# A change to a kernel

A Trainium2 kernel in raw Bass. Each change is traced through the code before it is run; then its result is given, and at the end why.

## The inputs

From the reference program:

~~~python
D_MODEL = 1024
BATCH = 1
SEQ = 256
DEPTH = 2
GRID_W = 64
CTX_LEN = 256
N_BRANCH = 3
BRANCH_W = 1024
Q_BLOCK = 128
EPS = 1e-6
ROPE_BASE = 10000.0
NEG_INF = -1e30
MLA_HEADS = 8
MLA_NOPE = 64
MLA_ROPE = 32
MLA_V = 128
MLA_Q_RANK = 384
MLA_KV_RANK = 256
DIFF_HEADS = 8
DIFF_HD = 64
DIFF_V = 2 * DIFF_HD
SWA_HEADS = 16
SWA_KV_HEADS = 4
SWA_GROUP = SWA_HEADS // SWA_KV_HEADS
SWA_HD = 64
WINDOW = 128
IN_SPLITS = (MLA_Q_RANK, MLA_KV_RANK, MLA_ROPE,
             DIFF_HEADS * 2 * DIFF_HD, DIFF_HEADS * 2 * DIFF_HD, DIFF_HEADS * DIFF_V,
             SWA_HEADS * SWA_HD, SWA_KV_HEADS * SWA_HD, SWA_KV_HEADS * SWA_HD,
             N_BRANCH * BRANCH_W, N_BRANCH * D_MODEL)
D_IN = sum(IN_SPLITS)
DEPTH_2 = 4
N_MIXERS = 3
CHUNK = 128
A_WIDTH = 2 * D_MODEL
A_GROUPS = 8
A_GROUP_DIM = A_WIDTH // A_GROUPS
HEAD_DIM = 128
B_HEADS = D_MODEL // HEAD_DIM
B_PATTERNS = ((128, 1), (512, 4), (2048, 16))
N_B_GROUPS = len(B_PATTERNS)
B_WIDTH = B_HEADS * HEAD_DIM
def setup_inputs(seed=0):
    out = dict(first_inputs(seed))
    for name, value in second_inputs(seed + 1).items():
        if name != "x":
            out[name + "_2"] = value
    return out
def setup_inputs(seed=0):
    import zlib
    import numpy as np
    out = dict(_drawn_inputs(seed))
    spreads = {}
    factors = {'b_mod': 3.304,
     'norm_g': 3.666,
     'mla_q_norm': 8.0,
     'mla_kv_norm': 8.0,
     'diff_subln': 6.383,
     'swa_sink': 8.0,
     'b_q_gain_2': 5.345,
     'b_k_gain_2': 6.35}
    for name, (base, spread) in spreads.items():
        noise = np.random.default_rng([zlib.crc32(name.encode()), seed]).standard_normal(out[name].shape)
        drawn = base * np.exp(spread * noise) if base else spread * noise
        out[name] = __import__('jax').numpy.asarray(drawn.astype(out[name].dtype))
    for name, factor in factors.items():
        out[name] = (out[name] * factor).astype(out[name].dtype)
    return out
~~~

## The kernel

This version passes the check below. Parts that the changes do not touch are left out, as marked.

~~~python
import math
from contextlib import ExitStack
import concourse.bass as bass
import numpy as np
from concourse import mybir
F32 = mybir.dt.float32
F32R = mybir.dt.float32r
ALU = mybir.AluOpType
ACT = mybir.ActivationFunctionType
AX_X = mybir.AxisListType.X
P = 128
D = 1024
KD = D // P
# ... lines 14 to 21 left out
SH, SG, SD = 16, 4, 64
OFF_QC, OFF_KV, OFF_DQ, OFF_DK, OFF_DV = 0, 384, 672, 1696, 2720
OFF_SQ, OFF_SKV, OFF_Z, OFF_GM = 3744, 4768, 5280, 8352
# ... lines 25 to 29 left out
PART_SLOTS = 4
KT = 2
# ... lines 32 to 35 left out
PT_SLOTS = {0: 3, 1: 3, 2: 4}
# ... lines 37 to 63 left out
    def up(self, name, key=None):
        self.count[name] = self.count.get(name, 0) + 1
        self.seen[name, key] = (name, self.count[name])
        return self.sem(name), 1
# ... lines 68 to 71 left out
    def at(self, name, key=None):
        if not self.known:
            return self.sem(name), 1
        other, value = self.known[name, key]
        if other == "emptied":
            return self.emptied(value)
        return self.sem(other), value
# ... lines 79 to 90 left out
    def empties(self, key):
        return self.sem(f"bank{self.bank(key)[0]}_emptied"), 1
class Unit:
    def __init__(self, kind, key, tiles, left, src, rows, col, width, **more):
        self.kind, self.key, self.tiles, self.left, self.width = kind, key, tiles, left, width
        kt = rows // P
        self.chunks = [(src, k, min(KT, kt - k), col, width) for k in range(0, kt, KT)]
        self.kt = kt
        self.more = more
        self.at = []
        self.riders = []
        self.pfirst = self.plast = None
def plan():
# ... lines 104 to 106 left out
    def gemm(*args, **more):
        return place(Unit(*args, **more))
    riding = [(sums, m) for sums in (modulation_unit(*lj) for lj in SUMMED) for m in range(D // (P * KT))]
    def place(u):
        u.pfirst = len(to_split)
        for n, chunk in enumerate(u.chunks):
            u.at.append(len(chunks))
            if u.kind != "mod":
                to_split.append(len(chunks))
            chunks.append(chunk)
            if u.key in CARRIERS and n % 2:
                sums, m = riding.pop(0)
                sums.at.append(len(chunks))
                u.riders.append((n, sums, m))
                chunks.append(sums.chunks[m])
        u.plast = len(to_split) - 1
        steps.append(("gemm", u, None))
        if u.riders and u.riders[-1][2] == len(u.riders[-1][1].chunks) - 1:
            steps.append(("modulation",) + u.riders[-1][1].key[1:])
        return u
# ... lines 127 to 131 left out
    for l in (0, 1):
        qt = ALL_TILES if l == 0 else LAT_TILES
        w_in = ("w_in", l)
# ... lines 135 to 170 left out
        gemm("z", ("z", l, 0, 0), qt, ("h", l), w_in, D, OFF_Z, 512, j=0, l=l, r=0, head=(l, 0, qt))
        with_turn(pend.pop(0))
        def finish(r):
            if r:
                gemm("z", ("z", l, r, 0), qt, ("h", l), w_in, D, OFF_Z + D * r, 512, j=0, l=l, r=r, tail=(l, r, qt))
            gemm("z", ("z", l, r, 1), qt, ("h", l), w_in, D, OFF_Z + D * r + 512, 512, j=1, l=l, r=r,
                 tail=None if r else (l, r, qt))
            for j in range(2):
                if r == 2 and j == 1:
# ... lines 180 to 192 stand in the diff
        for name, col, tiles in (("dq", OFF_DQ, qt), ("dk", OFF_DK, ALL_TILES)):
            for j in range(2):
                pend.append(gemm("rope", (name, l, j), tiles, ("h", l), w_in, D, col + 512 * j, 512, j=j, name=name))
                if len(pend) > 1:
                    with_turn(pend.pop(0))
        for j in range(2):
            if j:
                steps.append(("attend_first", l, 1, qt))
            gemm("value", ("dv", l, j), ALL_TILES, ("h", l), w_in, D, OFF_DV + 512 * j, 512, j=j,
# ... lines 202 to 300 left out
VALUE = {0: MV, 1: 2 * DHD, 2: SD}
# ... lines 302 to 311 left out
def program(nc, dram, out, known):
    ctx = ExitStack()
    with ctx:
        S = Signals(nc, ctx, known)
# ... lines 316 to 318 left out
        def place(name, shape, dt=F32, at=None):
            size = 4 * int(np.prod(shape[1:]))
            where = top[0] if at is None else at
            if at is None:
                top[0] += (size + 31) // 32 * 32
            return nc.alloc_sbuf_tensor_at(name, shape, dt, offset=where)
        X_AT = top[0]
        X = place("x", [P, 4, D])
        H_AT = top[0]
        HH = place("h_high", [P, KD, 512], F32R)
        HL = place("h_low", [P, KD, 512], F32R)
        RAW = place("w_raw", [P, RAW_SLOTS, KT, 512])
        WH_AT = top[0]
        WH = place("w_high_part", [P, PART_SLOTS, KT, 512], F32R)
        WL = place("w_low_part", [P, PART_SLOTS, KT, 512], F32R)
# ... lines 334 to 336 left out
        MODROW = PTS[:, 1024:1280]
        RT = place("rope_tmp", [P, 512])
        R = top[0]
        K16 = 16384
# ... lines 341 to 349 left out
        KL_Y = place("k_low_by_y", [P, 4, 512], F32R, at=R + 3 * K16)
        KL_ACC = place("k_low_by_acc", [P, 4, 512], F32R, at=R + 4 * K16)
        KL_K = place("k_low_by_k", [P, 4, 512], F32R, at=R + K16 + K16 // 2)
        V = place("v", [P, 4, D], at=R + 2 * K16)
        WINDOW = V[:, 0:2, 256:768]
        PTS_V = V[:, 2, 256:768]
# ... lines 356 to 361 stand in the diff
        CH = place("c_high", [P, 5, 512], F32R, at=R + 3 * K16)
# ... lines 363 to 368 stand in the diff
        SUMS_V = place("mod_sums_by_v", [P, 2, 512], at=R + 2 * K16 + 3 * K16 // 4)
        AH = place("acc_high", [P, KD, 512], F32R, at=H_AT + K16)
        AL = place("acc_low", [P, KD, 512], F32R, at=R + 3 * K16)
        JUNK4 = place("update_junk", [P, 4, D], at=R)
        JUNK = place("squares_junk", [P, 2, D], at=R)
        U = place("a_u", [P, 2, 2048], at=R)
        VV = place("a_v", [P, 2, 2048], at=R + K16)
        WIDEH = place("wide_high", [P, 16, 256], F32R, at=R + 2 * K16)
# ... lines 377 to 379 left out
        WST = place("a_ws_turned", [P, 8, P], at=R + 4 * K16 + 12288)
        QTB = place("b_q_turned", [P, NBG, BH, 256], at=R)
        KTB = place("b_k_turned", [P, NBG, BH, 256], at=R + 24576)
# ... lines 383 to 387 left out
        XC = place("c_x", [P, 2, 2048], at=R)
        YC = place("c_y", [P, 2, 2048], at=R + K16)
        MT = place("c_pool_matrix", [P, 4, 384], at=R + 4 * K16)
        IDENT = place("ident", [P, P])
# ... lines 392 to 399 left out
        COND = place("cond", [P, KD, 2])
# ... lines 401 to 423 left out
        banks = [ctx.enter_context(nc.psum_tensor(f"bank{b}", [P, 512], F32)) for b in range(8)]
# ... lines 425 to 433 left out
        def turned_at(r, n):
            slot = n % PT_SLOTS[r]
# ... lines 436 to 479 left out
        def left_high_low(left, k, t):
# ... lines 481 to 489 left out
            if left[0] == "pool":
                return WIDEH[:, 4 * left[1] + k, c:c + P], WIDEL[:, 4 * left[1] + k, c:c + P]
            s = slice(P * t, P * t + P)
            if left[0] == "c":
                return CH[:, k, s], CL[:, k, s]
            if left[0] == "ckv":
                return CH[:, 3 + k, s], CL[:, 3 + k, s]
# ... lines 497 to 502 stand in the diff
            if left[0] == "h" and left[1] < 2:
                return S.at("spare_read", ("turn", "h", left[1], k))
            if left[0] == "h":
                return S.emptied(("turn", "h2", left[1] - 2, k // 2))
            if left[0] == "c":
                return S.emptied(("turn", "c", left[1], k))
            if left[0] == "ckv":
# ... lines 510 to 515 stand in the diff
                return S.emptied(("turn", "by", k // 2))
            if left[0] == "wide":
                return S.emptied(("turn", "wide", left[1], k // 2))
            return S.emptied(("turn", "pool", 2 * left[1] + k // 2))
        def gate(l, s, j):
            if l:
# ... lines 522 to 546 left out
        acc_spill = nc.dram_tensor("acc_spill", [P, 4 * D], F32, kind="Internal").ap()
        block = ctx.enter_context(nc.Block())
        @block.sync
        def _(sp):
            def rows(name, src, at, count, which):
                sp.dma_start(ROWS[at:at + count, which, :], src).then_inc(S.sem("cond_landed"), 16)
            def weights(c):
# ... lines 554 to 557 left out
                _, _, kt, _, width = chunks[c]
                raw, (landed, _) = landing(c)
                sp.dma_start(raw[:, 0:kt, 0:width], chunk_src(c)).then_inc(landed, 16)
# ... lines 561 to 574 left out
        def _(pool):
            nc.gpsimd.memset(ONES[:, :], 1.0).then_inc(*S.up("ones"))
            def load(dst, src, name):
                pool.dma_start(dst, src).then_inc(S.sem(name), 16)
            def rows(name, src, at, count, which):
                load(ROWS[at:at + count, which, :], src, "rows_landed")
            def mix_maps(l, qt):
# ... lines 582 to 587 left out
                for n, (t, h) in enumerate(todo):
# ... lines 589 to 593 left out
                    nc.gpsimd.tensor_tensor(p0, p0, p1, ALU.add).then_inc(*S.up("maps_mixed", (l, t, h)))
                    S.same("probs", (l, 1, t, h), "maps_mixed")
            def sliding(l, qt):
                for t in qt:
                    for g in range(2):
# ... lines 599 to 603 left out
                        nc.gpsimd.tensor_tensor(ES[:, t % 2, hs], SINK[:, l, hs], NM[:, first:first + 8, 0],
                                                ALU.add).then_inc(*S.up("sink_moved", (l, t, g)))
# ... lines 606 to 625 left out
            for n in range(2):
                load(CSH[:, n, :, :], dram["k_rope_hd"][n].rearrange("(t p) f -> p t f", p=P), "tables_landed")
                load(CSB[:, n, :, :], dram["k_rope_b"][n].rearrange("(t p) f -> p t f", p=P), "tables_landed")
            for l in range(2):
                for n, name in enumerate(("diff_lq1", "diff_lk1", "diff_lq2", "diff_lk2")):
                    load(LAMV[:, l, n, :], dram[name][l:l + 1, :].to_broadcast([P, 64]), "small_landed")
                load(SINK[:, l, :], dram["swa_sink"][l:l + 1, :].to_broadcast([P, SH]), "small_landed")
            for t in ALL_TILES:
                for j in range(2):
                    pool.wait_ge(*S.emptied((("t", 0, 0, j), t)))
            load(acc_spill, ACC[:, :, :].rearrange("p t d -> p (t d)"), "acc_saved")
            mix_maps(0, ALL_TILES)
            for m in range(2):
                pool.wait_ge(*S.filled(("s", 0, 1, ALL_TILES[-1], DH - 1, m)))
            pool.wait_ge(S.sem("acc_saved"), 16)
            load(ACC[:, :, :].rearrange("p t d -> p (t d)"), acc_spill, "acc_back")
            load_window(0, ALL_TILES)
            sliding(0, ALL_TILES)
            for h in (SH - 2, SH - 1):
                pool.wait_ge(*S.filled(("s", 0, 2, ALL_TILES[-1], h, 0)))
            for t in ALL_TILES:
                x = dram["ctx"] if t in CTX_TILES else dram["x"]
                load(X[:, t, :], x[0, P * (t % 2):P * (t % 2) + P, :], f"x{t}_back")
            mix_maps(1, LAT_TILES)
            load_window(1, LAT_TILES)
# ... lines 651 to 662 left out
            pool.wait_ge(*S.filled(("turn", "acc", 1, KD - 1)))
# ... lines 664 to 677 left out
        def _(pe):
# ... lines 679 to 694 left out
            def once(event):
                sem, value = event
                if (str(sem), value) not in waited:
                    waited.add((str(sem), value))
# ... lines 699 to 702 left out
            def gemm(u, turned):
# ... lines 704 to 718 left out
                for n, (src, k0, kt, col, width) in enumerate(u.chunks):
# ... lines 720 to 733 left out
                    if u.more.get("tail") and n == 3 and u.more["r"] == 2:
                        turn_out(u.more["l"], u.more["tail"][2][-1], 1)
                    c = u.at[n]
                    pe.wait_ge(*S.at("w_low", c))
                    slot = part_of[c] % PART_SLOTS
                    for t in u.tiles:
                        if n == 0:
                            open_banks[t] = take("wide", (u.key, t))
                        b = open_banks[t]
# ... lines 743 to 750 stand in the diff
                            mm = pe.matmul(o, low, wh, start=False, stop=(k == u.kt - 1))
                        if n == len(u.chunks) - 1:
                            mm.then_inc(*fills(b))
                            if t == u.tiles[-1]:
                                S.same("w_used", c, f"bank{b}_filled")
                        elif t == u.tiles[-1]:
                            mm.then_inc(*S.up("w_used", c))
                if turned and not turns_inside(u):
                    turn_qk(turned)
            def ride(u, n, pool="out"):
# ... lines 761 to 770 left out
                for kk in range(KT):
                    for half in range(2):
                        a = 32 * (2 * kk + half)
                        mm = pe.matmul(banks[b][a:a + 2, 0:256], COND[:, k0 + kk, :],
                                       raw[:, kk, 256 * half:256 * half + 256], start=(n == 0), stop=last)
                if last:
                    mm.then_inc(*fills(b))
                    S.same("w_used", c, f"bank{b}_filled")
                else:
                    mm.then_inc(*S.up("w_used", c))
            def turn(key, parts, pool="turn", after=()):
# ... lines 782 to 784 left out
                for src, col in parts:
                    p, m = src.shape
                    mm = pe.transpose(banks[b][0:m, col:col + p], src, IDENT[0:p, 0:p])
                mm.then_inc(*fills(b))
# ... lines 789 to 808 left out
            def sum_up(l, j):
# ... lines 810 to 812 left out
                for f in range(4):
                    for s in summed_sides(l, j):
                        mm = pe.matmul(banks[b][:, 2 * f + s:2 * f + s + 1], mod_sums(l, j)[:, s, P * f:P * f + P],
                                       ONES[:, 0:1], start=True, stop=True)
                mm.then_inc(*fills(b))
            def select(l, j, pool):
# ... lines 819 to 821 left out
                for f in range(4):
                    mm = pe.matmul(banks[b][:, 2 * f:2 * f + 2], MODROW[0:98, P * (f % 2):P * (f % 2) + P],
                                   SEL[0:98, f // 2, :], start=True, stop=True)
                mm.then_inc(*fills(b))
# ... lines 826 to 846 left out
            def turn_qk(u):
                width, pieces = qk_parts(u)
# ... lines 849 to 864 left out
            def attend(l, r, qt, start=FIRST, stop=None):
                todo = items(l, r, qt)
                width = VALUE[r]
                for i in range(start, stop or len(todo)):
# ... lines 869 to 902 left out
                    if r < 2 and i >= PV_LAG:
# ... lines 904 to 914 left out
                        for n, kt in enumerate(kts):
                            mm = pe.matmul(banks[open_bank][:, width * gn:width * gn + width],
                                           pt[:, P * n:P * n + P], V[:, kt, vcol:vcol + width],
                                           start=(n == 0), stop=(n == len(kts) - 1))
                        if gn == GROUP[r] - 1:
                            mm.then_inc(*fills(open_bank))
                            S.same("pt_used", (l, r, n_item), f"bank{open_bank}_filled")
                        else:
                            mm.then_inc(*S.up("pt_used", (l, r, n_item)))
            def pair_values(l, todo, n):
# ... lines 925 to 934 left out
                for k, kt in enumerate(kts):
                    for m in range(2):
                        mm = pe.matmul(banks[b][64 * m:64 * m + 64, cols], V[:, kt, vcol:vcol + SD],
                                       turned_at(2, n + m)[:, P * k:P * k + P],
                                       start=(k == 0), stop=(k == len(kts) - 1))
                if h % 8 == 6:
                    mm.then_inc(*fills(b))
                    for m in range(2):
                        S.same("pt_used", (l, 2, n + m), f"bank{b}_filled")
                else:
                    mm.then_inc(*S.up("pt_used", (l, 2, n)))
# ... lines 946 to 951 left out
            def head_norm(l, qt):
                pass
            def turn_y(l, r, qt):
                for half in range(2):
                    turn_late(1 + half, [(("turn", "y", l, r, k), [(Y[:, t, P * k:P * k + P], P * t) for t in qt],
# ... lines 957 to 962 stand in the diff
            def gates(l, kinds):
                for s in kinds:
                    for j in range(2):
                        pe.wait_ge(*S.at("diag", (l, s, j)))
                        once(S.at("ones"))
                        b = take("out", ("gate", l, s, j))
                        n = 2 * s + j
                        pe.matmul(banks[b][:, :], ONES[:, :], stage(n), start=True, stop=True).then_inc(*fills(b))
# ... lines 971 to 982 left out
            def a_mix(i, j):
# ... lines 984 to 987 left out
                for t in LAT_TILES:
                    for g in range(0, 8, 2):
                        b = take("turn4", ("mix", i, t, g))
                        for q in range(2):
                            mm = pe.matmul(banks[b][:, 256 * q:256 * q + 256], WST[:, g + q, :],
                                           VV[:, t - 2, 256 * (g + q):256 * (g + q) + 256], start=True, stop=True)
                        mm.then_inc(*fills(b))
# ... lines 995 to 1006 left out
            def b_scores(i, t, h):
# ... lines 1008 to 1010 left out
                for g in range(NBG):
                    if g == 2 and t == 3:
                        mm.then_inc(*fills(b))
                        b = take(pool, ("bs", t, h, 1))
                    o = banks[b][:, nk * g:nk * g + nk] if not (g == 2 and t == 3) else banks[b][:, 0:nk]
                    mm = pe.matmul(o, QTB[:, g, h, P * (t - 2):P * (t - 2) + P], KTB[:, g, h, 0:nk],
                                   start=True, stop=True)
                mm.then_inc(*fills(b))
# ... lines 1019 to 1025 left out
            def b_attend():
                todo = [(t, h) for t in LAT_TILES for h in range(BH)]
                open_bank = None
                for i in range(FIRST, len(todo) + B_LAG + 1):
# ... lines 1030 to 1039 left out
                    if i > B_LAG:
# ... lines 1041 to 1052 left out
                        for q in range(3 * n):
                            mm = pe.matmul(banks[open_bank][:, P * (h % 4):P * (h % 4) + P], pt[:, P * q:P * q + P],
                                           VB[:, q // n, q % n, P * h:P * h + P],
                                           start=(q == 0), stop=(q == 3 * n - 1))
                        if h % 4 == 3:
                            mm.then_inc(*fills(open_bank))
                            S.same("b_pt_used", n_item, f"bank{open_bank}_filled")
                        else:
                            mm.then_inc(*S.up("b_pt_used", n_item))
# ... lines 1062 to 1068 left out
            def c_pool(q):
# ... lines 1070 to 1072 left out
                for h in range(2):
                    b = take("turn4", ("turn", "pool", 2 * q + h))
                    for n in range(2):
# ... lines 1076 to 1079 left out
                        mm = pe.matmul(o[:, P:256], XC[:, 1, c:c + P], MT[:, q, 256:384], start=False, stop=True)
                    mm.then_inc(*fills(b))
# ... lines 1082 to 1095 left out
        def _(act):
# ... lines 1097 to 1106 left out
            def link(ins):
                ins.then_inc(*S.up("scalar_step"))
                act.wait_ge(*S.nth("scalar_step", S.count["scalar_step"]))
            def prepare(upto):
                while prepared[0] < min(upto, len(to_split)):
                    n = prepared[0]
                    c = to_split[n]
                    _, _, kt, _, width = chunks[c]
# ... lines 1115 to 1117 left out
                    nc.scalar.activation(WH[:, n % PART_SLOTS, 0:kt, 0:width], raw[:, 0:kt, 0:width],
                                         ACT.Copy).then_inc(*S.up("w_high", c))
# ... lines 1120 to 1126 left out
            def gemm(u, turned):
                if turned and turns_inside(u):
                    prepare(u.plast + PART_SLOTS - 1)
                    turn_qk(turned)
                    turned = None
                if u.kind == "mod":
                    if u.key[2] == 3:
                        prepare(1)
                    take_modulation(u.key)
                    if u.key[2] == 3:
                        prepare(2)
                    return
                prepare(u.plast + PART_SLOTS)
                for n, t in enumerate(u.tiles):
                    take_out(u, t)
                    if turned:
                        turn_piece(turned, n)
                if turned:
                    for n in range(len(u.tiles), len(turned.tiles)):
                        turn_piece(turned, n)
                if u.key in before_norm:
                    prepare(u.plast + PART_SLOTS + 1)
                if u.key[0] == "z" and u.key[2:] == (0, 0):
                    load_table(ACT.Exp)
# ... lines 1151 to 1156 left out
            def x_scale(u, t):
                if u.left[0] != "h" or u.left[1] < 2:
                    return {}
                if ("rstd", u.left[1]) not in known_rstd:
                    known_rstd.add(("rstd", u.left[1]))
                    act.wait_ge(*S.at("rstd", u.left[1]))
                return {"scale": RSTD[:, t - 2:t - 1]}
            def take_out(u, t):
                w = u.width
                for key in ((u.key, t),):
# ... lines 1167 to 1214 left out
                    elif u.kind == "value":
                        j = u.more["j"]
                        nc.scalar.copy(V[:, t, 512 * j:512 * j + w], src[:, 0:w]).then_inc(*S.empties(key))
                    elif u.kind == "z" and u.key[2:] == (0, 0):
                        nc.scalar.activation(ACC[:, t, 0:512], src[:, :],
                                             ACT.Sigmoid).then_inc(*S.up("z_sigmoid", key))
                    elif u.kind in ("z", "a_z"):
# ... lines 1222 to 1230 stand in the diff
                                             **x_scale(u, t)).then_inc(*S.up("a_v_out", key))
                        nc.scalar.activation(take_spare(), src[:, :], ACT.Square,
                                             accum_out=STAT[:, 0, 4 * (t - 2) + j:4 * (t - 2) + j + 1], **x_scale(u, t)
                                             ).then_inc(*S.empties(key))
                    elif u.kind == "a_u":
                        j = u.more["j"]
# ... lines 1237 to 1252 left out
                    elif u.kind == "b_z":
                        j = u.more["j"]
                        nc.scalar.activation(YB[:, t - 2, 512 * j:512 * j + 512], src[:, :],
                                             ACT.Sigmoid, **x_scale(u, t)).then_inc(*S.up("b_sigmoid", key))
# ... lines 1257 to 1260 left out
                    elif u.kind == "c_z":
                        j = u.more["j"]
                        nc.scalar.activation(YC[:, t - 2, 512 * j:512 * j + 512], src[:, :],
                                             ACT.Sigmoid, **x_scale(u, t)).then_inc(*S.up("c_sigmoid", key))
# ... lines 1265 to 1268 left out
            def condition():
# ... lines 1270 to 1272 left out
                nc.scalar.activation(SIGC[:, :, :], src, ACT.Sigmoid).then_inc(*S.empties("cond"))
# ... lines 1274 to 1305 left out
            def turn_h(l, half):
                for k in range(KD) if half else ():
# ... lines 1308 to 1319 left out
                    nc.scalar.activation(HH[:, k, :], dst, ACT.Copy).then_inc(*S.up("turned_high", key))
            def split_h(which):
                for k in which:
# ... lines 1323 to 1326 left out
                    if k % 4 != 2:
# ... lines 1328 to 1333 left out
                        if k % 4 == 0:
                            last.then_inc(*S.up("turned_high", key))
# ... lines 1336 to 1338 left out
                    nc.scalar.activation(HH[:, k, :], dst, ACT.Copy).then_inc(*S.up("turned_high", key))
                    if k > 4:
                        prepare(k - 3)
            def high(key, dst, src, scale=None):
# ... lines 1343 to 1347 left out
                ins.then_inc(*S.up("turned_high", key))
# ... lines 1349 to 1383 left out
            def turn_piece(u, n):
                width, pieces = qk_parts(u)
                for t in u.tiles[n:n + 1]:
# ... lines 1387 to 1397 left out
                    nc.scalar.activation(hi, src, ACT.Copy, scale=scale or 1.0).then_inc(*S.up("turned_high", key))
# ... lines 1399 to 1466 left out
            def turn_y(l, r, qt):
                a = P * qt[0]
                for k in range(KD):
                    if k == 4:
                        prepare(by_key[("gm", l, r, 1)].pfirst + 1 + PART_SLOTS)
                    key = ("turn", "y", l, r, k)
                    col = VEC["subln"] + l
                    high(key, YH[:, k, a:512], ps(key)[:, a:512], scale=VCOL[:, col:col + 1] if r == 1 else None)
            def turn_acc(l, qt, half):
                if half == 0:
                    prepare(by_key[("t", l, 2, 1)].pfirst + 1 + PART_SLOTS)
# ... lines 1478 to 1483 stand in the diff
                for i in range(FIRST):
                    b_exponential(i, LAT_TILES[0], i)
            def b_exponential(i, t, h):
                nk = NBG * P * (t - 1)
                pr = STG[:, 768 * (i % 4):768 * (i % 4) + nk]
# ... lines 1489 to 1515 left out
            def turn_wide(i, q):
                for h in range(2):
                    k = 4 * q + 2 * h
                    key = ("turn", "wide", i, k // 2)
                    if i == 2:
# ... lines 1521 to 1525 left out
                        last.then_inc(*S.up("turned_high", key))
# ... lines 1527 to 1574 left out
        def _(dve):
# ... lines 1576 to 1581 left out
            def link(ins):
                ins.then_inc(*S.up("vector_step"))
                dve.wait_ge(*S.nth("vector_step", S.count["vector_step"]))
            def prepare(upto):
                while prepared[0] < min(upto, len(to_split)):
                    c = to_split[prepared[0]]
                    _, _, kt, _, width = chunks[c]
# ... lines 1589 to 1593 left out
                    v.tensor_tensor(WL[:, s, 0:kt, 0:width], raw[:, 0:kt, 0:width],
                                    WH[:, s, 0:kt, 0:width].bitcast(F32), ALU.subtract).then_inc(*S.up("w_low", c))
# ... lines 1596 to 1598 left out
            def add_modulation(c, sums, m):
# ... lines 1600 to 1610 left out
                for kk in range(KT):
                    k = KT * m + kk
                    for s in sides:
# ... lines 1614 to 1616 left out
                        else:
                            dve.wait_ge(*S.at("mod_step", (l, j, s, k - 1)))
                            ins = v.scalar_tensor_tensor(out=part, in0=raw[:, kk, :], scalar=scale, in1=part,
# ... lines 1620 to 1624 left out
            def low(key, dst, src, hi, scale=None):
                dve.wait_ge(*S.at("turned_high", key))
                if scale is None:
                    ins = v.tensor_tensor(dst, src, hi.bitcast(F32), ALU.subtract)
                else:
                    ins = v.scalar_tensor_tensor(out=dst, in0=src, scalar=scale, in1=hi.bitcast(F32),
                                                 op0=ALU.mult, op1=ALU.subtract)
                ins.then_inc(*S.empties(key))
            def rope(dst, src, n, width, cos, sin, after_last_read=None):
# ... lines 1634 to 1640 left out
                ins = v.tensor_tensor(dst, src, cosb, ALU.mult)
# ... lines 1642 to 1647 left out
            def gemm(u, turned):
                if turned and turns_inside(u):
                    prepare(u.plast + PART_SLOTS - 1)
                    turn_qk(turned)
                    turned = None
                if u.kind == "mod":
                    return
                prepare(u.plast + PART_SLOTS)
                for n, t in enumerate(u.tiles):
                    take_out(u, t)
                    if turned:
                        turn_piece(turned, n)
                if turned:
                    for n in range(len(u.tiles), len(turned.tiles)):
                        turn_piece(turned, n)
                if u.key in before_norm:
                    prepare(u.plast + PART_SLOTS + 1)
            def take_out(u, t):
                for key in ((u.key, t),):
# ... lines 1667 to 1691 left out
                    elif kind == "z" and u.key[2:] == (0, 0):
                        dve.wait_ge(*S.at("z_sigmoid", key))
                        v.tensor_tensor(ACC[:, t, cols], ACC[:, t, cols], src[:, :], ALU.mult).then_inc(*S.empties(key))
                        dve.wait_ge(*S.emptied(key))
                    elif kind in ("z", "a_z"):
# ... lines 1697 to 1699 left out
                        if kind == "z":
                            ins = v.tensor_tensor(sg, sg, src[:, :], ALU.mult)
                        else:
                            ins = v.scalar_tensor_tensor(out=sg, in0=src[:, :], scalar=RSTD[:, t - 2:t - 1], in1=sg,
# ... lines 1704 to 1712 left out
                        if kind == "z" and u.more["r"] == 1:
                            for q in range(4):
                                f, h = slice(P * q, P * q + P), 8 * t + 4 * j + q
                                ins = v.scalar_tensor_tensor(out=y[:, f], in0=y[:, f], scalar=STAT[:, 2, h:h + 1],
                                                             in1=sg[:, f], op0=ALU.mult, op1=ALU.mult)
                        else:
                            ins = v.tensor_tensor(y, y, sg, ALU.mult)
                        ins.then_inc(*S.up("spare_read", key))
                        S.same(name, k2, "spare_read")
                    elif kind == "branch":
# ... lines 1723 to 1737 stand in the diff
                        s = 0 if t in CTX_TILES else 1
                        dve.wait_ge(*S.filled(key))
                        dve.wait_ge(*S.emptied(("gate", l, s, j)))
                        if l == 0:
                            dve.wait_ge(S.sem(f"x{t}_back"), 16)
                        v.tensor_tensor(halves(RT[:, :]), halves(src[:, :]), gate(l, s, j),
# ... lines 1744 to 1749 left out
                    elif kind == "add":
                        dve.wait_ge(*S.filled(key))
                        v.tensor_tensor(X[:, t, cols], X[:, t, cols], src[:, :], ALU.add).then_inc(*S.empties(key))
# ... lines 1753 to 1758 left out
                    elif kind == "b_qk":
                        n = stage_no[key]
                        which, g = u.more["which"], u.more["g"]
                        slot = n % 4
# ... lines 1763 to 1765 left out
                        v.tensor_scalar(BST[:, slot, 1, :], BST[:, slot, 0, :], 1.0 / P, EPS, ALU.mult,
                                        ALU.add).then_inc(*S.up("b_variance", key))
# ... lines 1768 to 1789 left out
            def rope_in_place(x, n, width, cos, sin, key):
# ... lines 1791 to 1799 left out
                v.tensor_tensor(x, turned, scaled, ALU.add).then_inc(*S.up("staged", key))
# ... lines 1801 to 1808 left out
            def condition():
# ... lines 1810 to 1813 left out
                for half in range(2):
                    ins = v.tensor_tensor(SEL[:, half, :], IDENT[:, 32 * half:32 * half + 2],
# ... lines 1816 to 1820 left out
            def small():
# ... lines 1822 to 1824 left out
                v.tensor_reduce(LAMS[:, :, :], LAMP[:, :, :, :], AX_X, ALU.add).then_inc(*S.up("lam_sums"))
# ... lines 1826 to 1834 left out
            def modulation(l, j):
# ... lines 1836 to 1843 left out
                v.tensor_tensor(cols[:, :, sides], ps(key)[:, 0:8].rearrange("p (f s) -> p f s", s=2)[:, :, sides],
                                bias[:, :, sides], ALU.add).then_inc(*S.empties(key))
                dve.wait_ge(*S.emptied(key))
                modulated.add((l, j))
                for half in range(2) if l == 0 else ():
                    if j == half + 2:
                        a = VEC["norm_g"] + 4 * half
                        g = VCOL[:, a:a + 4].unsqueeze(2).to_broadcast([P, 4, 2])
                        v.scalar_tensor_tensor(out=HA[:, 0, 4 * half:4 * half + 4, :],
                                               in0=MODV[:, 0, KD + 4 * half:KD + 4 * half + 4, :], scalar=1.0, in1=g,
                                               op0=ALU.add, op1=ALU.mult).then_inc(*S.up("h_affine", (0, half)))
# ... lines 1855 to 1869 left out
            def norm(l, tiles):
# ... lines 1871 to 1877 left out
                else:
                    if l == 2:
                        ins = v.tensor_tensor(RSTD[:, :], RSTD[:, :], STAT[:, 2, 2:4], ALU.mult)
# ... lines 1881 to 1934 left out
            def turn_h2(i, half):
                if not half:
                    prepare(by_key[last_unit[i]].pfirst + 2 + PART_SLOTS)
                for k in (4 * half, 4 * half + 2):
                    key = ("turn", "h2", i, k // 2)
                    dve.wait_ge(*S.at("turned_high", key))
                    for q in range(2):
                        col = VEC["gain2"] + KD * i + k + q
                        ins = v.scalar_tensor_tensor(out=HL[:, k + q, 0:256], in0=ps(key)[:, 256 * q:256 * q + 256],
# ... lines 1944 to 1980 left out
            def turn_piece(u, n):
# ... lines 1982 to 1996 left out
                if u.kind in ("rope", "swa_k"):
                    for t in u.tiles[n:n + 1]:
                        key = ("turn", u.key, t)
                        hi, lo, scale = parted(u, t)
                        if u.key[0] == "dq" and u.key[1] == 0:
                            dve.wait_ge(S.sem("acc_saved"), 16)
# ... lines 2003 to 2063 left out
            def outputs(l, r, t, g):
# ... lines 2065 to 2080 left out
                if (r, g) == (0, 0):
                    for h in range(n):
                        f = slice(w * h, w * h + w)
                        ins = v.scalar_tensor_tensor(out=Y[:, t, f], in0=src[:, h, :], scalar=RL[:, t % 2, 0, h:h + 1],
# ... lines 2085 to 2099 left out
            def head_norm(l, qt):
                a = 8 * qt[0]
                v.tensor_scalar(STAT[:, 1, a:32], STAT[:, 0, a:32], 1.0 / P, EPS, ALU.mult,
                                ALU.add).then_inc(*S.up("head_variance", l))
# ... lines 2104 to 2106 left out
            def turn_y(l, r, qt):
                a = P * qt[0]
                for k in range(KD):
                    if k == 4:
                        prepare(by_key[("gm", l, r, 1)].pfirst + 1 + PART_SLOTS)
                    key = ("turn", "y", l, r, k)
                    col = VEC["subln"] + l
                    low(key, YL[:, k, a:512], ps(key)[:, a:512], YH[:, k, a:512],
                        scale=VCOL[:, col:col + 1] if r == 1 else None)
            def turn_acc(l, qt, half):
                if half == 0:
                    prepare(by_key[("t", l, 2, 1)].pfirst + 1 + PART_SLOTS)
# ... lines 2119 to 2124 stand in the diff
            def gate_diagonals(l, kinds):
                for s in kinds:
                    for j in range(2):
                        st = stage(2 * s + j)
                        for q in range(4):
                            f = 2 * KD + 4 * j + q
# ... lines 2131 to 2151 left out
            def a_norm(i):
                link(v.tensor_reduce(STAT[:, 2, 0:2], STAT[:, 0, 0:8].rearrange("p (t q) -> p t q", t=2), AX_X, ALU.add))
                v.tensor_scalar(STAT[:, 1, 0:2], STAT[:, 2, 0:2], 1.0 / 2048, EPS, ALU.mult,
                                ALU.add).then_inc(*S.up("a_variance", i))
# ... lines 2156 to 2161 left out
            def a_mix(i, j):
                for t in LAT_TILES:
                    for g in range(0, 8, 2):
# ... lines 2165 to 2167 left out
                        for q in range(2):
                            col = VEC2["b_s"] + 8 * j + g + q
                            u = U[:, t - 2, 256 * (g + q):256 * (g + q) + 256]
                            ins = v.scalar_tensor_tensor(out=u, in0=ps(key)[:, 256 * q:256 * q + 256],
# ... lines 2172 to 2174 left out
            def turn_wide(i, q):
                for h in range(2):
                    k = 4 * q + 2 * h
                    key = ("turn", "wide", i, k // 2)
                    if i == 2:
                        dve.wait_ge(*S.at("turned_high", key))
                        for n in range(2):
                            col = VEC2["c_scale"] + k + n
                            ins = v.scalar_tensor_tensor(out=WIDEL[:, k + n, :], in0=ps(key)[:, 256 * n:256 * n + 256],
# ... lines 2184 to 2210 left out
            def b_attend():
                todo = [(t, h) for t in LAT_TILES for h in range(BH)]
                for i in range(FIRST, len(todo) + B_LAG + 3):
# ... lines 2214 to 2221 left out
                    if i >= B_LAG + 3 and todo[i - B_LAG - 3][1] % 4 == 3:
# ... lines 2223 to 2233 left out
                        v.tensor_tensor(y, y, RT[:, :], ALU.mult).then_inc(*S.up("b_y", (t, g)))
# ... lines 2235 to 2311 left out
~~~

## The check

Each version is built for the chip and then run in the instruction-level simulator with its race detector on. The run must end, and the outputs must be finite and agree with the reference within bounds. A version can fail by a data race, a semaphore race, a deadlock, NaN or inf, wrong values, a read of memory that it has not written, or a refusal by the build. The simulator fills memory that was never written with NaN and refuses most reads of bytes that still belong to an earlier tile.

## Change 1, to the kernel above

~~~diff
--- before.py
+++ after.py
@@ -180,13 +180,15 @@
                     steps.append(("gate_diagonals", l, (0, 1) if l == 0 else (1,)))
                 if j == 1:
                     steps.append(("turn_y", l, r, qt))
-                gemm("gm", ("gm", l, r, j), qt, ("h", l), w_in, D, OFF_GM + D * r + 512 * j, 512, j=j)
+                gemm("gm", ("gm", l, r, j), qt, ("h", l), w_in, D, OFF_GM + D * r + 512 * j, 512, j=j,
+                     across=l == 0)
             if r == 2:
                 steps.append(("gates", l, (0, 1) if l == 0 else (1,)))
             for j in range(2):
                 if r == 2 and j == 1:
                     steps.append(("turn_acc", l, qt, 0))
-                gemm("branch", ("t", l, r, j), qt, ("y", l, r), ("w_branch", l, r), D, 512 * j, 512, j=j, r=r, l=l)
+                gemm("branch", ("t", l, r, j), qt, ("y", l, r), ("w_branch", l, r), D, 512 * j, 512, j=j, r=r, l=l,
+                     across=l == 0)
         steps.append(("attend", l, 0, qt))
         finish(0)
         pend = []
@@ -356,6 +358,7 @@
         OUT_V = V[:, 3, 256:768]
         Y = place("y", [P, 4, D], at=R + 3 * K16)
         ACC = place("acc", [P, 4, D], at=R + 4 * K16)
+        ACC_T = place("acc_turned", [P, KD, 512], at=R + 4 * K16)
         YH = place("y_high", [P, KD, 512], F32R, at=R)
         YL = place("y_low", [P, KD, 512], F32R, at=R + K16)
         MC = place("mla_c", [P, 4, QR + KVR + ROT], at=R + 3 * K16 + 20480)
@@ -363,6 +366,7 @@
         CL = place("c_low", [P, 5, 512], F32R, at=R + 3 * K16 + 10240)
         XN = place("x_normed", [P, 4, D], at=R + 3 * K16)
         G = place("g", [P, 4, D], at=R + 2 * K16)
+        G_T = place("g_turned", [P, KD, 512], at=R + 2 * K16)
         GATE = place("gate", [P, 2, D], at=H_AT)
         GATE_LAT = place("gate_lat", [P, KD, 512], at=H_AT)
         SUMS_X = place("mod_sums_by_x", [P, 2, 512], at=X_AT)
@@ -497,6 +501,13 @@
             if left[0] == "acc":
                 return AH[:, k, s], AL[:, k, s]
             return YH[:, k, s], YL[:, k, s]
+        def left_all(left, k):
+            return (HH[:, k, :], HL[:, k, :]) if left[0] == "h" else (YH[:, k, :], YL[:, k, :])
+        def gated_sum(u, t):
+            j = u.more["j"]
+            if u.more["across"]:
+                return ACC_T[:, 4 * j + t, :], G_T[:, 4 * j + t, :]
+            return ACC[:, t, 512 * j:512 * j + 512], G[:, t, 512 * j:512 * j + 512]
         def left_ready(left, k):
             if left[0] == "cond":
                 return S.at("cond")
@@ -510,6 +521,8 @@
                 return S.emptied(("turn", "c", left[1], 3 + k))
             if left[0] == "y":
                 return S.emptied(("turn", "y", left[1], left[2], k))
+            if left[0] == "acc" and left[1] == 0:
+                return S.at("acc_split", k)
             if left[0] == "acc":
                 return S.emptied(("turn", "acc", left[1], k))
             if left[0] == "by":
@@ -743,8 +756,16 @@
                         for kk in range(kt):
                             k = k0 + kk
                             once(left_ready(u.left, k))
+                            o = banks[b][:, 0:width]
+                            if u.more.get("across"):
+                                high, low = left_all(u.left, k)
+                                block = slice(P * t, P * t + P)
+                                wh, wl = WH[:, slot, kk, block], WL[:, slot, kk, block]
+                                pe.matmul(o, wh, high, start=(k == 0), stop=False)
+                                pe.matmul(o, wh, low, start=False, stop=False)
+                                mm = pe.matmul(o, wl, high, start=False, stop=(k == u.kt - 1))
+                                continue
                             high, low = left_high_low(u.left, k, t)
-                            o = banks[b][:, 0:width]
                             wh, wl = WH[:, slot, kk, 0:width], WL[:, slot, kk, 0:width]
                             pe.matmul(o, high, wh, start=(k == 0), stop=False)
                             pe.matmul(o, high, wl, start=False, stop=False)
@@ -957,6 +978,8 @@
                                           "turn4", [("y_gated", (l, r, t, half)) for t in qt])
                                          for k in range(4 * half, 4 * half + 4)])
             def turn_acc(l, qt, half):
+                if l == 0:
+                    return
                 turn_late(1 if half else 2, [(("turn", "acc", l, k), [(ACC[:, t, P * k:P * k + P], P * t) for t in qt],
                                               "turn4", [("acc_summed", (l, 2, t, half)) for t in qt])
                                              for k in range(4 * half, 4 * half + 4)])
@@ -1222,9 +1245,7 @@
                         nc.scalar.activation(take_spare(), src[:, :], ACT.Sigmoid,
                                              **x_scale(u, t)).then_inc(*S.up("spare_written", key))
                     elif u.kind == "gm":
-                        j = u.more["j"]
-                        nc.scalar.activation(G[:, t, 512 * j:512 * j + 512], src[:, :],
-                                             ACT.Sigmoid).then_inc(*S.empties(key))
+                        nc.scalar.activation(gated_sum(u, t)[1], src[:, :], ACT.Sigmoid).then_inc(*S.empties(key))
                     elif u.kind == "a_v":
                         j = u.more["j"]
                         nc.scalar.activation(VV[:, t - 2, 512 * j:512 * j + 512], src[:, :], ACT.Identity,
@@ -1478,6 +1499,10 @@
                 a = P * qt[0]
                 for k in range(4 * half, 4 * half + 4):
                     key = ("turn", "acc", l, k)
+                    if l == 0:
+                        act.wait_ge(*S.at("acc_summed", (0, 2, k % 4, half)))
+                        nc.scalar.activation(AH[:, k, :], ACC_T[:, k, :], ACT.Copy).then_inc(*S.up("turned_high", key))
+                        continue
                     high(key, AH[:, k, a:512], ps(key)[:, a:512])
             def b_first():
                 load_table(ACT.Exp)
@@ -1723,15 +1748,16 @@
                         l, r = u.more["l"], u.more["r"]
                         dve.wait_ge(*S.filled(key))
                         dve.wait_ge(*S.emptied((("gm", l, r, j), t)))
+                        total, g = gated_sum(u, t)
                         if r == 0:
-                            v.tensor_tensor(ACC[:, t, cols], src[:, :], G[:, t, cols], ALU.mult).then_inc(*S.empties(key))
+                            v.tensor_tensor(total, src[:, :], g, ALU.mult).then_inc(*S.empties(key))
                             dve.wait_ge(*S.emptied(key))
                         else:
-                            v.tensor_tensor(RT[:, :], src[:, :], G[:, t, cols], ALU.mult).then_inc(*S.empties(key))
+                            v.tensor_tensor(RT[:, :], src[:, :], g, ALU.mult).then_inc(*S.empties(key))
                             dve.wait_ge(*S.emptied(key))
                             if l == 0 and r == 1:
                                 dve.wait_ge(S.sem("acc_back"), 16)
-                            link(v.tensor_tensor(ACC[:, t, cols], ACC[:, t, cols], RT[:, :], ALU.add))
+                            link(v.tensor_tensor(total, total, RT[:, :], ALU.add))
                             S.same("acc_summed", (l, r, t, j), "vector_step")
                     elif kind == "update":
                         l = u.more["l"]
@@ -2119,6 +2145,11 @@
                 a = P * qt[0]
                 for k in range(4 * half, 4 * half + 4):
                     key = ("turn", "acc", l, k)
+                    if l == 0:
+                        dve.wait_ge(*S.at("turned_high", key))
+                        v.tensor_tensor(AL[:, k, :], ACC_T[:, k, :], AH[:, k, :].bitcast(F32),
+                                        ALU.subtract).then_inc(*S.up("acc_split", k))
+                        continue
                     low(key, AL[:, k, a:512], ps(key)[:, a:512], AH[:, k, a:512])
             def gates(l, kinds):
                 pass
~~~

### Trace

1. Hunks in order.
- Plan: `gm` and `branch` units gain `across=l == 0`.
- Buffers: `ACC_T` at `R + 4 * K16` and `G_T` at `R + 2 * K16`, both `[P, KD, 512]`, alias `ACC` and `G`.
- Helpers: `left_all` and `gated_sum`.
- `left_ready`: for `acc` of layer 0, waits on the new event `acc_split`, key k.
- PE `gemm`: swaps stationary and moving operands when `across`.
- PE `turn_acc`: returns at once for l == 0, so 8 transposes and their "turn4" bank uses go.
- ACT `gm` take-out: writes through `gated_sum`.
- ACT `turn_acc`, l == 0: waits `acc_summed`, copies `ACC_T` to `AH`.
- DVE branch take-out: uses `total, g`.
- DVE `turn_acc`, l == 0: subtracts to `AL`, increments `acc_split`.

2. Shapes of the swapped product. For l == 0, `qt` is `ALL_TILES`, four tiles, so t = 0..3 now names a 128-column block of the 512-wide unit. `pe.matmul(o, wh, high, ...)` has `wh` as [128, 128] and `high` as [128, 512], giving 128 features by 512 tokens, 2048 bytes, one bank exactly. k = 0 opens with `start=(k == 0)` on the first of three products; k = 7 closes on the third with `stop=(k == u.kt - 1)`. The terms are high·high, low·high, high·low, the same three as before. The `continue` skips only the old body; `mm` is set, so the increments after the kk loop see the last matmul. The local `block` shadows the outer name only inside this `gemm`; the decorators use the outer one.

3. Does the feature index agree everywhere? `gm` j=1, t=2 reads columns OFF_GM + D·r + 512 + 256.. and writes `G_T[:, 6, :]`. Branch j=1, t=2 reads columns 512 + 256.. and writes `ACC_T[:, 6, :]`. Block 6 is features 768..895 on both sides. The consumer reads `AH[:, k, s]` with features on partitions and tokens in s, which is what `ACC_T[:, 6, :]` holds. No transpose is needed.

4. Are all 512 tokens of the moving operand written? `HH[:, k, :]` is written whole. `YH[:, k, a:512]` has a = 128·qt[0] = 0 in layer 0, and `YL` likewise. The waits `left_ready` for "h" and "y" are per k and cover all columns, so `left_all` reads nothing new in time.

5. Aliasing of `G_T`. Size 8·512·4 = 16384 bytes, equal to `G` and `V`. The order of overwriting changes: j=0 now fills V tiles 0 and 1 completely, j=1 tiles 2 and 3. Could `WINDOW`, `V[:, 0:2, 256:768]`, still be needed? It serves the sliding attention, whose scores precede its value products, and PE issues those before the `gm` units. ACT's write follows the filling of the `gm` bank; the Trainium skill's TensorE page states that matmuls start and complete in program order, so V's PE reads are over. `PTS_V` and `OUT_V` lie in tiles 2 and 3, overwritten only by j=1 now, later than before.

6. The other direction: the next writer of that region after the branch reads `G_T`. `load_window` is left out, but the old `WINDOW` bytes were read by j=0 and j=1 of tiles 0 and 1; now they are read only by j=0, t = 0..3. DVE waits `emptied(key)` after every multiplication, so any wait on a j=1 read covers all j=0 reads. `OUT_V` bytes are read by j=1, t = 2, 3; formerly t = 3 of both j. The last reader is still (j=1, t=3). The value units write V after the next projections have gone through the wide banks that DVE emptied.

7. `ACC_T` and the spill. Pool waits `S.emptied((("t", 0, 0, j), t))` for all eight pairs, each increment sitting on the write of `total`; together they cover k = 0..7. The save and the load back are flat copies of the same bytes, so the layout survives. r == 1 keeps `dve.wait_ge(S.sem("acc_back"), 16)` before its first read-modify-write.

8. `ACC` also holds the gated z of (0, 0) in `ACC[:, t, 0:512]`. Branch j=0 now covers all columns of tiles 0 and 1 instead of half of each tile. The z scratch in tiles 2 and 3 is destroyed in j=1. Its use goes into Y, which must be complete before `turn_y` and so before any branch bank is filled; the write waits `S.filled(key)`. That closes it.

9. The new chain on ACT. For k = 5, half = 1, the wait is `acc_summed` (0, 2, 1, 1), recorded by `S.same("acc_summed", (l, r, t, j), "vector_step")` for j=1, t=1, which wrote `ACC_T[:, 4·1+1, :]`. For k = 3 the key is (0, 2, 3, 0), block 3. The recorded step is the `link` of the add, so the sum has completed.

10. `AH` lies at `H_AT + K16`, the bytes of `HL`. Can the ACT copy overwrite `HL` while `gm` still reads it? `acc_summed` for r = 2 follows DVE's wait on the filled branch bank, and that fill follows every `gm` matmul on PE. The removed PE transposes gave no stronger order. `AL` lies on `Y`; its last PE reads are the y transposes, before the branch products that need `("turn", "y", ...)`. DVE's wait on `turned_high` carries that.

11. `acc_split`: eight increments, all from DVE, strict FIFO by the Trainium skill's PSUM page, k = 0..7 giving values 1..8. PE's wait for k follows the subtraction, which follows the copy, so both `AH` and `AL` are ready. One incrementing engine, so no other increment can meet the wait. Later writers of `ACC` in layer 1 follow PE matmuls that needed `acc_split`, so the new ACT and DVE reads are ordered before them.

12. Could it deadlock? At half 0 both engines run `prepare(by_key[("t", l, 2, 1)].pfirst + 1 + PART_SLOTS)`, whose last chunk, pfirst + 4, needs the slot of chunk pfirst, so PE must finish chunk 0 of that unit. PE needs y, weights and wide banks; DVE emptied those of unit (t, 0, 2, 0) in the preceding step. Then ACT waits for sums already made, and DVE for ACT. At half 1 DVE has already summed j=1 before its `turn_acc`. The step adding half 1 is not printed, but its existing place must precede the consumer of k = 4..7. No cycle appears.

13. Removed signals: `filled` and `emptied` of ("turn", "acc", 0, k). The printed uses are `left_ready`, now diverted, and Pool's wait with layer 1, which remains. Other uses in left-out lines cannot be settled. Operands: ACT reads SBUF fp32 and writes F32R; DVE's subtraction is fp32 inputs to F32R as in `low`. Both are legal. Layer 1 carries `across=False`, so `u.more["across"]` exists there.

14. Weighing: no printed line breaks. The riskiest access is ACT's write of `AH` over `HL` straight after a DVE sum; `act.wait_ge(*S.at("acc_summed", (0, 2, k % 4, half)))` together with DVE's `S.filled(key)` closes it. The forecast is a pass, with residual risk in unseen waits on the removed events.

Verdict before the run: it passes the check (chance of passing: 86 in 100).

### Result

The version read memory that it had not written, or went out of bounds.

~~~text
RuntimeError: Attempt to read data for sbuf tensor acc_72 (id: 29) accessed memory that's potentially conflicting with
  - acc_turned_73 (line 326, 
~~~

## Trying a fix

The message refuses a read made through `acc_72` (id 29), because its bytes may conflict with `acc_turned_73`; "line 326" belongs to the latter's entry, which is cut there. `ACC` and the new `ACC_T` share `R + 4 * K16`. In layer 0 the r == 0 branch products now write `total`, a view of `ACC_T`. After all eight `emptied` waits Pool runs `load(acc_spill, ACC[...])`, the first printed read of those sums by the old name. The added `ACC_T` line of `gated_sum` set this off. The bytes are right; their owner is not. A repair must save through `ACC_T`. The load back has the same slip reversed: it writes `ACC`, and the r == 1 addition reads `ACC_T`. Both transfers need the new name; layer 1 keeps `ACC`.

~~~diff
--- before.py
+++ after.py
@@ -647,10 +647,10 @@
                 for j in range(2):
                     pool.wait_ge(*S.emptied((("t", 0, 0, j), t)))
-            load(acc_spill, ACC[:, :, :].rearrange("p t d -> p (t d)"), "acc_saved")
+            load(acc_spill, ACC_T[:, :, :].rearrange("p t d -> p (t d)"), "acc_saved")
             mix_maps(0, ALL_TILES)
             for m in range(2):
                 pool.wait_ge(*S.filled(("s", 0, 1, ALL_TILES[-1], DH - 1, m)))
             pool.wait_ge(S.sem("acc_saved"), 16)
-            load(ACC[:, :, :].rearrange("p t d -> p (t d)"), acc_spill, "acc_back")
+            load(ACC_T[:, :, :].rearrange("p t d -> p (t d)"), acc_spill, "acc_back")
             load_window(0, ALL_TILES)
             sliding(0, ALL_TILES)
~~~

The save now reads the tensor that the branch products wrote, and the load back restores ownership to the tensor that r == 1 and `turn_acc` read. Both views flatten to 4096 floats per partition, so `acc_spill`, the counts and the waits stay as they are. No space is added. The remaining risk is a left-out read through `ACC`, `G` or `V`, or a left-out wait on the removed turn events, that the early stop hid. A pass is likely. Chance of passing: 85 in 100.

The patched version passed the check.

The run confirms that reading and restoring the sums under one name ends the refusal; the patched version was not run on a chip. Neither transfer was tested alone. The patch changes names only: the program moves the same bytes in the same order, so it only quiets the check, and gives up nothing. "A repair must save through `ACC_T`" is too strong: `gated_sum` and both `turn_acc` bodies could index the same blocks through `ACC`.

## Why change 1 failed

The check's statement refuses most reads of bytes that still belong to an earlier tile. The message shows what that means here: bytes last written as `ACC_T` cannot be read as `ACC`. Before the change, the sums were written, spilled and restored as `ACC`.

Only the checker objects. The copy out and back is flat, and the waits on the sums, `acc_saved` and `acc_back` order it. So the printed code gives a chip the same bytes; that was not run.

The trace in hindsight. Step 7 went wrong: "The save and the load back are flat copies of the same bytes, so the layout survives." That is true of the bytes, but it assumed without checking that the simulator lets one name read what another wrote. The check says it "refuses most reads of bytes that still belong to an earlier tile". The step visited the very line and did not ask under which name it reads.

Step 14's "no printed line breaks" falls with it. It ranked ACT's write of `AH` over `HL` as the riskiest access, although a write after ordered reads raises no such refusal.

The block arithmetic of steps 5, 6 and 8 recounts correctly: j = 0 covers elements 0 to 2047, j = 1 the rest. Step 1 miscounts, without consequence: each of the 8 "turn4" bank uses took one `pe.transpose` per tile of `qt`, so 32 transposes go, not 8.

To carry over. When a change adds a second tensor name over live bytes, list every remaining reader and writer under the old name, DMA spills and restores included, and check that each read goes through the name that last wrote. Equal addresses and correct waits alone do not satisfy this simulator.
